# Layer-1 gate weight combinations formed on the fly, with the fourth fusion, the spatial bias and the fused-weight sums rescheduled

A Trainium2 kernel in Tile, reviewed for correctness before it was run.

## The reference

~~~python
import jax, jax.numpy as jnp
from jax import lax
import numpy as np
D_MODEL = 1024
BATCH = 1
SEQ = 2048
DEPTH = 2
GRID_W = 64
CTX_LEN = 256
N_MIXERS = 3
NORM_EPS = 1e-6
A_WIDTH = 2 * D_MODEL
A_CHUNK = 128
A_GROUPS = 8
B_WIDTH = 2 * D_MODEL
B_WINDOWS = (2, 4, 8, 16)
B_GROUP_W = B_WIDTH // len(B_WINDOWS)
C_HEAD_DIM = 64
C_Q_HEADS = D_MODEL // C_HEAD_DIM
C_KV_HEADS = C_Q_HEADS // 4
C_GROUP = C_Q_HEADS // C_KV_HEADS
C_QW = C_Q_HEADS * C_HEAD_DIM
C_KVW = C_KV_HEADS * C_HEAD_DIM
C_WINDOW = 128
C_BLOCK = 128
ROPE_THETA = 10000.0
kernel_name = 'hybrid_gmlp_pool_swa_prefix_dit'
def _rmsnorm(x, g):
    xf = x.astype(jnp.float32)
    y = xf * lax.rsqrt(jnp.mean(xf * xf, axis=-1, keepdims=True) + NORM_EPS)
    return (y * g.astype(jnp.float32)).astype(x.dtype)
def _layernorm(x, g, b):
    xf = x.astype(jnp.float32)
    mu = jnp.mean(xf, axis=-1, keepdims=True)
    var = jnp.mean(jnp.square(xf - mu), axis=-1, keepdims=True)
    y = (xf - mu) * lax.rsqrt(var + NORM_EPS) * g.astype(jnp.float32) + b.astype(jnp.float32)
    return y.astype(x.dtype)
def _chunk_gmlp(h, w_in, vn_g, vn_b, w_s, b_s, w_out):
    bn, L, _ = h.shape
    u, v, gate = jnp.split(h @ w_in, 3, axis=-1)
    u = jax.nn.gelu(u)
    v = _layernorm(jax.nn.gelu(v), vn_g, vn_b)
    vc = v.reshape(bn, L // A_CHUNK, A_CHUNK, A_GROUPS, A_WIDTH // A_GROUPS)
    s = jnp.einsum('gpq,bnqgc->bnpgc', w_s, vc) + b_s.T[None, None, :, :, None]
    y = u * s.reshape(bn, L, A_WIDTH)
    return (y * jax.nn.silu(gate)) @ w_out
def _centred_mean(p, w):
    bn, L, ch = p.shape
    cs = jnp.concatenate([jnp.zeros((bn, 1, ch), jnp.float32),
                          jnp.cumsum(p.astype(jnp.float32), axis=1)], axis=1)
    t = jnp.arange(L)
    lo = jnp.clip(t - w // 2, 0, L)
    hi = jnp.clip(t + w // 2, 0, L)
    cnt = (hi - lo).astype(jnp.float32)
    return ((cs[:, hi] - cs[:, lo]) / cnt[None, :, None]).astype(p.dtype)
def _multiscale_pool(h, w_in, w_grp, scale, w_out):
    p, gate = jnp.split(h @ w_in, 2, axis=-1)
    groups = jnp.split(p, len(B_WINDOWS), axis=-1)
    pooled = jnp.stack([_centred_mean(g, w) - g for g, w in zip(groups, B_WINDOWS)], axis=2)
    mixed = jnp.einsum('blgc,gcd->blgd', pooled, w_grp).reshape(h.shape[0], h.shape[1], B_WIDTH) * scale
    return (mixed * jax.nn.silu(gate)) @ w_out
def _axial_rope_tables(rows):
    row = jnp.repeat(jnp.arange(rows), GRID_W).astype(jnp.float32)
    col = jnp.tile(jnp.arange(GRID_W), rows).astype(jnp.float32)
    n_freq = C_HEAD_DIM // 4
    inv = ROPE_THETA ** (-jnp.arange(n_freq, dtype=jnp.float32) / n_freq)
    ang = jnp.concatenate([row[:, None] * inv, col[:, None] * inv], axis=-1)
    return jnp.cos(ang), jnp.sin(ang)
def _apply_rope(x, cos, sin):
    shp = (1, cos.shape[0]) + (1,) * (x.ndim - 3) + (cos.shape[1],)
    c = cos.reshape(shp)
    s = sin.reshape(shp)
    x1, x2 = jnp.split(x.astype(jnp.float32), 2, axis=-1)
    return jnp.concatenate([x1 * c - x2 * s, x2 * c + x1 * s], axis=-1).astype(x.dtype)
def _heads_q(t):
    return t.reshape(t.shape[:2] + (C_KV_HEADS, C_GROUP, C_HEAD_DIM))
def _heads_kv(t):
    return t.reshape(t.shape[:2] + (C_KV_HEADS, C_HEAD_DIM))
def _banded_attention(q, k, v, kc, vc, sink):
    bn, S = q.shape[:2]
    lc = kc.shape[1]
    nb = S // C_BLOCK
    span = C_BLOCK + 2 * C_WINDOW
    pad = ((0, 0), (C_WINDOW, C_WINDOW), (0, 0), (0, 0))
    kp = jnp.pad(k, pad)
    vp = jnp.pad(v, pad)
    scale = C_HEAD_DIM ** -0.5
    rel = jnp.arange(C_BLOCK)[:, None] + C_WINDOW - jnp.arange(span)[None, :]
    band = jnp.abs(rel) <= C_WINDOW
    sink_b = sink.astype(jnp.float32).reshape(C_KV_HEADS, C_GROUP)[None, :, :, None, None]
    neg = jnp.finfo(jnp.float32).min
    def one_block(n):
        start = n * C_BLOCK
        qb = lax.dynamic_slice_in_dim(q, start, C_BLOCK, axis=1)
        kb = lax.dynamic_slice_in_dim(kp, start, span, axis=1)
        vb = lax.dynamic_slice_in_dim(vp, start, span, axis=1)
        kpos = start - C_WINDOW + jnp.arange(span)
        valid = band & ((kpos >= 0) & (kpos < S))[None, :]
        s_loc = jnp.einsum('bqkgd,bskd->bkgqs', qb, kb).astype(jnp.float32) * scale
        s_loc = jnp.where(valid, s_loc, neg)
        s_ctx = jnp.einsum('bqkgd,bskd->bkgqs', qb, kc).astype(jnp.float32) * scale
        s_snk = jnp.broadcast_to(sink_b, s_loc.shape[:-1] + (1,))
        p = jax.nn.softmax(jnp.concatenate([s_loc, s_ctx, s_snk], axis=-1), axis=-1)
        p_loc = p[..., :span].astype(v.dtype)
        p_ctx = p[..., span:span + lc].astype(v.dtype)
        return (jnp.einsum('bkgqs,bskd->bqkgd', p_loc, vb)
                + jnp.einsum('bkgqs,bskd->bqkgd', p_ctx, vc))
    outs = lax.map(one_block, jnp.arange(nb))
    return jnp.moveaxis(outs, 0, 1).reshape(bn, S, C_QW)
def _context_attention(qc, kc, vc, sink):
    scale = C_HEAD_DIM ** -0.5
    s = jnp.einsum('bqkgd,bskd->bkgqs', qc, kc).astype(jnp.float32) * scale
    sink_b = sink.astype(jnp.float32).reshape(C_KV_HEADS, C_GROUP)[None, :, :, None, None]
    s = jnp.concatenate([s, jnp.broadcast_to(sink_b, s.shape[:-1] + (1,))], axis=-1)
    p = jax.nn.softmax(s, axis=-1)[..., :-1].astype(vc.dtype)
    o = jnp.einsum('bkgqs,bskd->bqkgd', p, vc)
    return o.reshape(qc.shape[0], qc.shape[1], C_QW)
def _n_of_kind(kind):
    return len(range(kind, DEPTH, N_MIXERS))
def setup_inputs(seed: int = 0) -> dict:
    key = jax.random.key(seed)
    ks = iter(jax.random.split(key, 32))
    nrm = lambda shape, s: jax.random.normal(next(ks), shape, jnp.float32) * s
    nA, nB, nC = _n_of_kind(0), _n_of_kind(1), _n_of_kind(2)
    D = D_MODEL
    return {
        'x': nrm((BATCH, SEQ, D), 1.0),
        'c': nrm((BATCH, D), 1.0),
        'ctx': nrm((BATCH, CTX_LEN, D), 1.0),
        'c_ctx': nrm((D,), 1.0),
        'ada_w': nrm((DEPTH, D, 3 * D), 0.5 * D ** -0.5),
        'ada_b': nrm((DEPTH, 3 * D), 0.02),
        'norm_g': 1.0 + nrm((DEPTH, D), 0.02),
        'final_g': 1.0 + nrm((D,), 0.02),
        'gmlp_w_in': nrm((nA, D, 3 * A_WIDTH), D ** -0.5),
        'gmlp_vnorm_g': 1.0 + nrm((nA, A_WIDTH), 0.02),
        'gmlp_vnorm_b': nrm((nA, A_WIDTH), 0.02),
        'gmlp_w_s': nrm((nA, A_GROUPS, A_CHUNK, A_CHUNK), A_CHUNK ** -0.5),
        'gmlp_b_s': 1.0 + nrm((nA, A_GROUPS, A_CHUNK), 0.02),
        'gmlp_w_out': nrm((nA, A_WIDTH, D), A_WIDTH ** -0.5),
        'pool_w_in': nrm((nB, D, 2 * B_WIDTH), D ** -0.5),
        'pool_w_grp': nrm((nB, len(B_WINDOWS), B_GROUP_W, B_GROUP_W), B_GROUP_W ** -0.5),
        'pool_scale': 1.0 + nrm((nB, B_WIDTH), 0.1),
        'pool_w_out': nrm((nB, B_WIDTH, D), B_WIDTH ** -0.5),
        'attn_w_in': nrm((nC, D, 2 * C_QW + 2 * C_KVW), D ** -0.5),
        'attn_sink': nrm((nC, C_Q_HEADS), 1.0),
        'attn_w_out': nrm((nC, C_QW, D), C_QW ** -0.5),
    }
def reference(x, c, ctx, c_ctx, ada_w, ada_b, norm_g, final_g,
              gmlp_w_in, gmlp_vnorm_g, gmlp_vnorm_b, gmlp_w_s, gmlp_b_s, gmlp_w_out,
              pool_w_in, pool_w_grp, pool_scale, pool_w_out,
              attn_w_in, attn_sink, attn_w_out):
    ROWS = x.shape[1] // GRID_W
    cos, sin = _axial_rope_tables(ROWS)
    cond_lat = jax.nn.silu(c.astype(jnp.float32))
    cond_ctx = jax.nn.silu(c_ctx.astype(jnp.float32))
    for i in range(DEPTH):
        kind = i % N_MIXERS
        j = i // N_MIXERS
        ctx_out = any(l % N_MIXERS == 2 for l in range(i + 1, DEPTH))
        ctx_in = ctx_out or kind == 2
        shift, scale, gate = jnp.split((cond_lat @ ada_w[i] + ada_b[i]).astype(x.dtype), 3, axis=-1)
        h = _rmsnorm(x, norm_g[i]) * (1 + scale[:, None]) + shift[:, None]
        if ctx_in:
            shift_c, scale_c, gate_c = jnp.split((cond_ctx @ ada_w[i] + ada_b[i]).astype(ctx.dtype), 3, axis=-1)
            hc = _rmsnorm(ctx, norm_g[i]) * (1 + scale_c) + shift_c
        if kind == 0:
            args = (gmlp_w_in[j], gmlp_vnorm_g[j], gmlp_vnorm_b[j], gmlp_w_s[j], gmlp_b_s[j], gmlp_w_out[j])
            y = _chunk_gmlp(h, *args)
            if ctx_out:
                yc = _chunk_gmlp(hc, *args)
        elif kind == 1:
            args = (pool_w_in[j], pool_w_grp[j], pool_scale[j], pool_w_out[j])
            y = _multiscale_pool(h, *args)
            if ctx_out:
                yc = _multiscale_pool(hc, *args)
        else:
            w_in = attn_w_in[j]
            q, k, v, g_att = jnp.split(h @ w_in, [C_QW, C_QW + C_KVW, C_QW + 2 * C_KVW], axis=-1)
            q = _apply_rope(_heads_q(q), cos, sin)
            k = _apply_rope(_heads_kv(k), cos, sin)
            v = _heads_kv(v)
            kc, vc = jnp.split(hc @ w_in[:, C_QW:C_QW + 2 * C_KVW], 2, axis=-1)
            kc = _heads_kv(kc)
            vc = _heads_kv(vc)
            o = _banded_attention(q, k, v, kc, vc, attn_sink[j])
            y = (o * jax.nn.silu(g_att)) @ attn_w_out[j]
            if ctx_out:
                qc = _heads_q(hc @ w_in[:, :C_QW])
                gc = hc @ w_in[:, C_QW + 2 * C_KVW:]
                yc = (_context_attention(qc, kc, vc, attn_sink[j]) * jax.nn.silu(gc)) @ attn_w_out[j]
        x = x + gate[:, None] * y
        if ctx_out:
            ctx = ctx + gate_c * yc
    return _rmsnorm(x, final_g)
_first_inputs = setup_inputs
def setup_inputs(seed=0):
    import zlib
    import numpy as np
    out = dict(_first_inputs(seed))
    spreads = {}
    factors = {'ada_b': 2.738,
     'norm_g': 6.745,
     'final_g': 2.871,
     'gmlp_vnorm_g': 8.0,
     'gmlp_vnorm_b': 8.0,
     'gmlp_b_s': 8.0,
     'pool_scale': 3.297}
    for name, (base, spread) in spreads.items():
        noise = np.random.default_rng([zlib.crc32(name.encode()), seed]).standard_normal(out[name].shape)
        drawn = base * np.exp(spread * noise) if base else spread * noise
        out[name] = __import__('jax').numpy.asarray(drawn.astype(out[name].dtype))
    for name, factor in factors.items():
        out[name] = (out[name] * factor).astype(out[name].dtype)
    return out
_narrow_inputs = setup_inputs
def setup_inputs(seed=0):
    out = dict(_narrow_inputs(seed))
    wider = {'final_g': 3.37, 'gmlp_vnorm_g': 4.19, 'gmlp_vnorm_b': 4.3, 'gmlp_b_s': 4.42}
    for name, times in wider.items():
        mean = out[name].mean()
        out[name] = (mean + times * (out[name] - mean)).astype(out[name].dtype)
    return out
_drawn_inputs = setup_inputs
def setup_inputs(seed=0):
    import zlib
    import numpy as np
    out = dict(_drawn_inputs(seed))
    spreads = {}
    factors = {}
    for name, (base, spread) in spreads.items():
        noise = np.random.default_rng([zlib.crc32(name.encode()), seed]).standard_normal(out[name].shape)
        drawn = base * np.exp(spread * noise) if base else spread * noise
        out[name] = __import__('jax').numpy.asarray(drawn.astype(out[name].dtype))
    for name, factor in factors.items():
        out[name] = (out[name] * factor).astype(out[name].dtype)
    return out
~~~

## The kernel before

This version passed the check below.

Parts that the change does not touch are left out, as marked.

~~~python
from collections import deque
from contextlib import ExitStack
from functools import partial
import numpy as np
import concourse.bass as bass
import concourse.tile as tile
from concourse import mybir
from concourse.masks import make_identity
from concourse._compat import with_exitstack
F32 = mybir.dt.float32
F32R = mybir.dt.float32r
AF = mybir.ActivationFunctionType
ALU = mybir.AluOpType
P = 128
D = 1024
L = 2048
KD = D // P
NC = 16
TB = 512
W2 = 2 * TB
WIN = (2, 4, 8, 16)
EPS = 1e-6
SMALL = (("c", KD), ("ada_b0", 24), ("ada_b1", 24), ("norm_g0", KD), ("norm_g1", KD),
         ("vn_g", NC), ("vn_b", NC), ("pool_scale", NC), ("final_g", KD))
NPAIR = 9
LAST = ((W2 - 8, 388), (W2 + 380, 388), (W2 + 768, 256))
class Stream:
    LEAD = 4
    def __init__(self):
        self.jobs, self.ready, self.loaded, self.made, self.ahead = [], {}, 0, 0, 3
    def add(self, *jobs):
        self.jobs.extend(jobs)
        return list(range(len(self.jobs) - len(jobs), len(self.jobs)))
    def make(self, n=1):
        for _ in range(n):
            while self.loaded < min(len(self.jobs), self.made + 1 + self.LEAD):
                load = self.jobs[self.loaded][0]
                if load is not None:
                    load()
                self.loaded += 1
            if self.made < len(self.jobs):
                self.ready[self.made] = self.jobs[self.made][1]()
                self.made += 1
    def get(self, i):
        self.make(max(0, i + self.ahead + 1 - self.made))
        return self.ready[i]
@with_exitstack
def hybrid_kernel(ctx: ExitStack, tc: tile.TileContext, a: dict):
    nc = tc.nc
    cst = ctx.enter_context(tc.tile_pool(name="cst", bufs=1))
    big = ctx.enter_context(tc.tile_pool(name="big", bufs=1))
    pair_pool = ctx.enter_context(tc.tile_pool(name="pair", bufs=NPAIR))
    sp = ctx.enter_context(tc.tile_pool(name="sp", bufs=2))
    ps = ctx.enter_context(tc.tile_pool(name="ps", bufs=8, space=bass.MemoryType.PSUM))
    dram = ctx.enter_context(tc.tile_pool(name="dram", bufs=1, space=bass.MemoryType.DRAM))
    wf_d = dram.tile([8, 2, P, 2, 4, P], F32, name="wf_d")
    t_d = dram.tile([2, 8, 2, P, W2], F32, name="t_d")
    x1_d = dram.tile([KD, P, L], F32, name="x1_d")
    x2_d = dram.tile([KD, P, W2], F32, name="x2_d")
    v_d = dram.tile([2, 8, P, 8, 2 * P], F32, name="v_d")
    y_d = dram.tile([NC, P, L], F32, name="y_d")
    y1_d = dram.tile([NC, P, L], F32, name="y1_d")
    bt_d = dram.tile([8, P, 2 * P], F32, name="bt_d")
    BIG = {"A": 6, "V": 4, "Q": 2, "X": 2}
    def bigtile(tag, dtype=F32R, name="big"):
        return big.tile([P, W2 * 2], dtype, name=name, tag=tag, bufs=BIG[tag])
    wk = None
    WK = {}
    def work(tag, width=512):
        return wk.tile([P, WK[tag][0]], F32, name=tag, tag=tag, bufs=WK[tag][1])[:, 0:width]
    def bank(name="ps"):
        return ps.tile([P, 512], F32, name=name, tag="ps")
    def part(pair, *idx):
        return tuple(t[idx] for t in pair)
    every = slice(None)
    def mm3(out, w, x, first, last, onto=False):
        nc.tensor.matmul(out, w[0], x[0], start=first and not onto, stop=False, skip_group_check=onto)
        nc.tensor.matmul(out, w[0], x[1], start=False, stop=False, skip_group_check=onto)
        nc.tensor.matmul(out, w[1], x[0], start=False, stop=last, skip_group_check=onto)
    def put(pair, src):
        nc.scalar.copy(pair[0], src)
        nc.vector.tensor_sub(pair[1], src, pair[0].bitcast(F32))
    side = deque()
    def do_side(n=1000):
        for _ in range(min(n, len(side))):
            side.popleft()()
    st = Stream()
    def st_load(dst, src):
        st.last = nc.sync.dma_start(dst, src).ins
    def load(dst, src):
        with tc.issue_after(st.last):
            nc.sync.dma_start(dst, src)
    def new_pair():
        return (pair_pool.tile([P, 512], F32R, name="whi", tag="whi"),
                pair_pool.tile([P, 512], F32R, name="wlo", tag="wlo"))
    RAW = {}
    def raw_tile():
        return RAW["pool"].tile([P, W2], F32, name="raw", tag="raw")
    def split(src):
        p = new_pair()
        put(p, src)
        return p
    def half_jobs(src, step=W2):
        box = []
        def load():
            box.append(raw_tile())
            for o in range(0, W2, step):
                st_load(box[0][:, o:o + step], src()[:, o:o + step])
        return (load, lambda: split(box[0][:, 0:512])), (None, lambda: split(box[0][:, 512:W2]))
    def halves(src, step=W2):
        return st.add(*half_jobs(src, step))
    ORDER = (1, 2, 4, 6, 7, 5, 3)
    def unit_jobs(q):
        m = {}
        def load():
            r1, r2 = r = [raw_tile(), raw_tile()]
            for kh in range(2):
                st_load(r[kh], q(kh))
            m["b"] = r1[:, 0:512], r1[:, 512:W2], r2[:, 0:512], r2[:, 512:W2]
        def j1():
            return split(m["b"][0])
        def j2():
            return split(m["b"][2])
        def j4():
            b11, b12, b21, b22 = m["b"]
            nc.vector.tensor_sub(b11, b12, b11)
            m["t2"] = work("t2")
            nc.vector.tensor_sub(m["t2"], b22, b11)
            nc.vector.tensor_sub(b21, b21, m["t2"])
            return split(b21)
        def j7():
            b11, b12, b21, b22 = m["b"]
            nc.vector.tensor_sub(b12, b22, b12)
            return split(b12)
        return [(load, j1), (None, j2), (None, j4), (None, lambda: split(m["t2"])), (None, j7),
                (None, lambda: split(m["b"][0])), (None, lambda: split(m["b"][3]))]
    def unit_jobs_made(m, c, q):
        src = ((q, 0, 0), (q, 1, 0), (t_d, 1, 0), (t_d, 1, 1), (t_d, 0, 1), (t_d, 0, 0), (q, 1, 1))
        jobs, box = [], []
        for i, (t, kh, nh) in enumerate(src):
            o = (i % 2) * 512
            def load(i=i, o=o, t=t, kh=kh, nh=nh):
                if i % 2 == 0:
                    box.append(raw_tile())
                src = t_d[m, c, kh] if t is t_d else q(kh)
                st_load(box[-1][:, o:o + 512], src[:, nh * 512:nh * 512 + 512])
            jobs.append((load, lambda i=i, o=o: split(box[i // 2][:, o:o + 512])))
        return jobs
    def two_units(u, g, mixed):
        n = 3 if mixed else len(ORDER)
        i = st.add(*u[:n], *g[:n], *u[n:], *g[n:])
        m = len(ORDER) + n
        return dict(zip(ORDER, i[:n] + i[2 * n:m])), dict(zip(ORDER, i[n:2 * n] + i[m:]))
    def wf(c, kh):
        return wf_d[c, kh].rearrange("p h k n -> p (h k n)")
    def half_job(src):
        box = []
        def load():
            box.append(raw_tile()[:, 0:512])
            st_load(box[0], src())
        return st.add((load, lambda: split(box[0])))[0]
    def fusion_jobs(g):
        rhs, lhs = [], [[], []]
        for kh in range(2):
            for cc in range(4):
                if kh == 0 and cc % 2 == 0:
                    rhs += halves(lambda cc=cc: a["pool_grp"][g, cc // 2], 512 if g == 0 and cc == 0 else W2)
                lhs[kh].append(half_job(lambda kh=kh, cc=cc: a["pool_wpT"][g, cc, :, kh * 512:kh * 512 + 512]))
        return rhs, lhs
    VORDER = (1, 2, 6, 7, 5, 3, 4)
    def v_jobs():
        out = []
        for n in range(2):
            row, low, last = [None] * 4, [None] * 4, [None] * 4
            both = []
            def first(k, n=n, row=row):
                def load():
                    r = raw_tile()
                    st_load(r, a["g_wv"][n, k])
                    row[k] = r[:, 0:512], r[:, 512:W2]
                return load, lambda: split(row[k][0])
            def second(k, n=n, low=low, both=both):
# ... lines 183 to 188 left out
            def sixth(k, n=n, row=row, low=low, last=last):
                def load():
                    last[k] = work("s")
                    st_load(last[k], a["g_wv"][n, k + 4, :, 512:W2])
                def make():
                    b11, b12 = row[k]
                    nc.vector.tensor_sub(b11, b12, b11)
                    t2 = work("t2")
                    nc.vector.tensor_sub(t2, last[k], b11)
                    nc.vector.tensor_sub(low[k], low[k], t2)
                    return split(t2)
                return load, make
            def seventh(k, row=row, last=last):
                def make():
                    b12 = row[k][1]
                    nc.vector.tensor_sub(b12, last[k], b12)
                    return split(b12)
                return None, make
            made = {1: first, 2: second, 6: sixth, 7: seventh,
                    5: lambda k, row=row: (None, lambda: split(row[k][0])),
                    3: lambda k, last=last: (None, lambda: split(last[k])),
                    4: lambda k, low=low: (None, lambda: split(low[k]))}
            out.append({pn: st.add(*[made[pn](k) for k in range(4)]) for pn in VORDER})
        return out
    def ug_jobs():
        return [two_units(unit_jobs(lambda kh, c=c: a["g_wu"][c, kh]), unit_jobs(lambda kh, c=c: a["g_wg"][c, kh]), False)
                for c in range(8)]
    def y0_job(c, b):
# ... lines 217 to 221 left out
    def c_jobs(y, w):
        jobs = []
        for c in range(0, NC, 2):
            h = [half_jobs(lambda c=c: w[c]) for c in (c, c + 1)]
            i = st.add(y(c), h[0][0], y(c + 1), h[1][0], h[0][1], h[1][1])
            jobs.append(((i[0], i[2]), (i[1], i[3]), (i[4], i[5])))
        return jobs
    def c0_jobs(b):
        return c_jobs(lambda c: y0_job(c, b), a["g_wo"])
    def y1_job(c, t0, n, pair):
        box = []
        def load():
            box.append(work("g", n))
            st_load(box[0], y1_d[c, :, t0:t0 + n])
        def make():
            p = pair()
            put(p, box[0])
            return p
        return load, make
    def c1_jobs(t0, n):
        return c_jobs(lambda c: y1_job(c, t0, n, lambda: part(new_pair(), every, slice(0, n))), a["p_wo"])
    def c2_jobs(t0, n):
        held = []
        def y(c):
            def pair():
                if c % 4 == 0:
                    tag = ("V", "V", "Q", "X")[c // 4]
                    held.append((bigtile(tag), bigtile(tag)))
                return part(held[c // 4], every, slice((c % 4) * 512, (c % 4) * 512 + n))
            return st.add(y1_job(c, t0, n, pair))
        def w(c, h):
            return [half_job(lambda: a["p_wo"][c][:, h * 512:h * 512 + 512])]
        ys, ws = [], [[], []]
        for c in range(NC):
            ys += y(c)
            ws[0] += w(c, 0)
        for c in range(NC):
            ws[1] += w(c, 1)
        return ys, ws
    jf = [fusion_jobs(g) for g in range(4)]
    jv, jug, jc0 = [], [], []
    for b in (0, 2):
        jv.append(v_jobs())
        jug.append(ug_jobs())
        jc0 += [c0_jobs(b), c0_jobs(b + 1)]
    def pg_jobs():
        return [two_units(unit_jobs_made(0, c, partial(wf, c)),
                          unit_jobs_made(1, c, lambda kh, c=c: a["p_wg"][c, kh]), False) for c in range(8)]
    FIRST = ((0, 508), (508, 508))
    jpg = [pg_jobs()]
    jc1 = [c1_jobs(*s) for s in FIRST]
    jpg.append(pg_jobs())
    jc2 = [c2_jobs(*s) for s in LAST]
    l0_stack = ExitStack()
    RAW["pool"] = l0_stack.enter_context(tc.tile_pool(name="raw0", bufs=6))
    wk = l0_stack.enter_context(tc.tile_pool(name="wk0", bufs=1))
    WK.update(g=(512, 9), s=(512, 4), th=(512, 1), t2=(512, 2), ra=(512, 1), x=(512, 2), bw=(3 * P, 1))
    st.ahead = 4
    st.get(0)
    smalls = cst.tile([P, sum(w for _, w in SMALL)], F32, name="smalls")
    nc.gpsimd.dma_start(smalls, a["smalls"])
    small, o = {}, 0
    for name, w in SMALL:
        small[name] = smalls[:, o:o + w]
        o += w
    c_sb, vg, vb, psc, fg = (small[n] for n in ("c", "vn_g", "vn_b", "pool_scale", "final_g"))
    ada_b = [small[f"ada_b{i}"] for i in range(2)]
    norm_g = [small[f"norm_g{i}"] for i in range(2)]
    ident = cst.tile([P, P], F32, name="ident")
    make_identity(nc, ident)
    ones = cst.tile([P, P], F32, name="ones")
    nc.gpsimd.memset(ones, 1.0)
    nhalf = cst.tile([P, 8], F32, name="nhalf")
    nc.gpsimd.memset(nhalf, -0.5)
    for t in (vg, vb, psc):
        nc.gpsimd.tensor_scalar_mul(t, t, 0.5)
    warm = bank("warm")
    for i in range(10):
        nc.tensor.matmul(warm[:, 0:P], ones, ones, start=True, stop=True)
    th8 = cst.tile([P, KD], F32, name="th8")
    nc.scalar.activation(th8, c_sb, AF.Tanh, scale=0.5)
    cond = cst.tile([P, KD], F32, name="cond")
    nc.vector.scalar_tensor_tensor(cond, th8, 1.0, c_sb, ALU.add, ALU.mult)
    nc.vector.tensor_scalar_mul(cond, cond, 0.5)
    mod = [cst.tile([P, 24], F32, name=f"mod{i}") for i in range(2)]
    acol = [cst.tile([P, KD], F32, name=f"acol{i}") for i in range(2)]
    def ahead(n, fetch, places=2):
        got = []
        def get(i):
            while len(got) < min(n, i + 1 + places):
                got.append(fetch(len(got)))
            return got[i]
        return get
    def ada_steps(i, g0, ng, raw, acc_tile):
        box = []
        cols = slice(g0 * P, (g0 + ng) * P)
        def fetch(k):
            r = raw()[:, 0:ng * P]
            load(r, a["ada_w"][i, k, :, cols])
            return r
        row = ahead(KD, fetch, 1)
        def step(k):
            if k == 0:
# ... lines 325 to 327 left out
            if k == 0:
                nc.vector.tensor_scalar_mul(acc, r, cond[:, 0:1])
            else:
                nc.vector.scalar_tensor_tensor(acc, r, cond[:, k:k + 1], acc, ALU.mult, ALU.add)
        def last():
            acc = box[0]
            pm = bank("pm")
            for m in range(ng):
                nc.tensor.matmul(pm[:, m:m + 1], acc[:, m * P:(m + 1) * P], ones[:, 0:1], start=True, stop=True)
            s = slice(g0, g0 + ng)
            nc.vector.tensor_add(mod[i][:, s], pm[:, 0:ng], ada_b[i][:, s])
# ... lines 339 to 351 left out
    class Rms:
# ... lines 353 to 363 left out
        def root(self):
# ... lines 365 to 370 left out
            msq = sp.tile([P, 4], F32, name="msq")
            self.r = sp.tile([P, 4], F32, name="r0")
            tmp = sp.tile([P, 4], F32, name="r1")
# ... lines 374 to 386 left out
        def spread(self, keep=False):
# ... lines 388 to 395 left out
            self.out = sp.tile([P, 512], F32, name="rrow", tag="rrow", bufs=2)[:, 0:n]
# ... lines 397 to 403 left out
    def src1(b):
        return lambda d: x1_d[d, :, b * TB:(b + 1) * TB]
    def fetched_rms(src, n, acc, sq, wait=0, kept=None):
        rms = Rms(n, acc, sq)
        def fetch(d):
            x = work(sq if kept is None else "g", n)
            load(x, src(d))
# ... lines 411 to 424 left out
    QN = {"A11": "A", "A12": "A", "A22": "A", "S1": "V", "S3": "V", "S2": "Q", "S4": "X"}
    class Rows:
        def __init__(self, i, src, rms):
            self.i, self.src, self.rms, self.q = i, src, rms, {}
        def quarter(self, name, k):
# ... lines 430 to 432 left out
            return part(self.q[name], every, slice(k * 512, k * 512 + 512))
        def fetch(self, half, d, tile_of):
            x = tile_of()
            load(x, self.src[half](d))
# ... lines 437 to 448 left out
        def sum_steps(self, tile_of):
            xs = {}
            def fetch(k):
                xs[k] = [self.fetch(h, kh * 4 + k, tile_of) for h in range(2) for kh in range(2)]
            def mods(k):
# ... lines 454 to 470 left out
            def three(k):
                h11, h12, h21, s = xs[k]
                nc.vector.tensor_sub(h12, h12, s)
                put(self.quarter("S4", k), h12)
            return [partial(fetch, 0)] + [partial(f, k) for k in range(4) for f in (mods, one, two, three)]
        def rest_steps(self, rows, others):
            xs = {}
            def one(k):
                xs[k] = others[k], others[4 + k]
                for kh, x in enumerate(xs[k]):
                    self.modulate(1, kh * 4 + k, x)
                put(self.quarter("A22", k), xs[k][1])
            def two(k):
# ... lines 484 to 492 left out
            def four(k):
# ... lines 494 to 498 left out
                put(self.quarter("S4", k), t)
            return ([partial(f, k) for k in range(4) for f in (one, two, three)],
                    [partial(four, k) for k in range(4)])
        def operand(self, name):
            return [self.quarter(name, k) for k in range(4)]
    NAME = {1: "A11", 6: "S2", 2: "A12", 7: "S3", 4: "A22", 5: "S1", 3: "S4"}
    def unit(rows, idx, dest, done):
        o11, o12, o21, o22 = dest
        held = []
        def step(pn, pace=1):
            w = st.get(idx[pn])
            x = rows.operand(NAME[pn])
            b = bank("pu")
            for k in range(4):
                mm3(b, part(w, every, slice(k * P, (k + 1) * P)), x[k], k == 0, k == 3)
# ... lines 514 to 522 left out
            elif pn == 7:
                nc.vector.tensor_add(o22, o12, b)
                nc.vector.tensor_add(o21, o22, held[0])
                done(2)
            elif pn == 5:
                nc.vector.tensor_add(o22, o22, b)
                nc.vector.tensor_add(o12, o12, b)
                done(3)
            else:
                nc.vector.tensor_add(o12, o12, b)
                done(1)
            do_side(pace)
        return step
    def fuse(g):
        for kh in range(2):
            pf = [bank("pf") for _ in range(4)]
            for cc in range(4):
                x = st.get(rhs_lhs(g)[0][cc])
                w = st.get(rhs_lhs(g)[1][kh][cc])
                for k in range(4):
                    mm3(pf[k], part(w, every, slice(k * P, (k + 1) * P)), x, cc == 0, cc == 3)
                do_side((1, 2, 2, 3)[g])
            for kk in range(4):
                t = work("t2")
                nc.scalar.copy(t, pf[kk])
                nc.gpsimd.dma_start(
                    wf_d[(g % 2) * 4:(g % 2) * 4 + 4, kh, :, g // 2, kk, :].rearrange("j p n -> p j n"),
                    t.rearrange("p (j n) -> p j n", j=4))
    def rhs_lhs(g):
        return jf[g]
    def sum_quarters(m, c, q):
        box = []
        def fetch():
            for kh in range(2):
                for o in (0, 512):
                    box.append(work(("x", "x", "ra", "th")[len(box)]))
                    load(box[-1], q(kh)[:, o:o + 512])
        def sums():
            b11, b12, b21, b22 = box
            nc.vector.tensor_sub(b11, b12, b11)
            nc.vector.tensor_sub(b12, b22, b12)
            nc.vector.tensor_sub(b22, b22, b11)
            nc.vector.tensor_sub(b21, b21, b22)
            for j in range(4):
                nc.gpsimd.dma_start(t_d[m, c, j // 2, :, (j % 2) * 512:(j % 2) * 512 + 512], box[j])
        return [fetch, sums]
    def spaced(jobs):
        return [g for fetch, sums in jobs for g in (fetch, rest, sums, rest)]
    def rest():
        pass
    xbig, xb = [], []
    def row_start(d):
        if d == len(xb):
            if d % 4 == 0:
                xbig.append(bigtile("X", F32, "xb"))
            xb.append(xbig[-1][:, (d % 4) * 512:(d % 4) * 512 + 512])
            load(xb[d], src0(0)(d))
        return xb[d]
    def bias_steps():
        box = []
        def fetch():
            box.append(bigtile("V", F32, "bt"))
            for q in range(2):
                box.extend((work("s"), work("s")))
                load(box[-2], a["w_sT"][:, q * 512:q * 512 + 512])
                load(box[-1], a["b_s"][:, q * 512:q * 512 + 512].broadcast_to([P, 512]))
        def make():
            bt = box[0]
            for q in range(2):
                wsT, bsb = box[2 * q + 1:2 * q + 3]
                nc.gpsimd.tensor_scalar_mul(bsb, bsb, 0.5)
                pw = bank("pw")
                nc.tensor.matmul(pw, ones, wsT, start=True, stop=True)
                for g in range(4 * q, 4 * q + 4):
                    for c in (2 * g, 2 * g + 1):
                        nc.vector.scalar_tensor_tensor(
                            bt[:, c * P:(c + 1) * P], pw[:, (g % 4) * P:(g % 4 + 1) * P], vb[:, c:c + 1],
                            bsb[:, (g % 4) * P:(g % 4 + 1) * P], ALU.mult, ALU.add)
            nc.gpsimd.dma_start(bt_d.rearrange("g p n -> p g n"), bt.rearrange("p (g n) -> p g n", g=8))
        return [fetch, make]
    rms0 = [Rms(TB, "ra", "x")]
    ada = ada_steps(0, 0, 16, lambda: bigtile("V", F32, "araw"), lambda: bigtile("V", F32, "aacc"))
    rs = rms0[0].steps(row_start)
    rows = Rows(0, [src0(0), src0(1)], rms0)
    others = []
    rms, steps = fetched_rms(src0(1), TB, "ra", "x", 2, others)
    rms0.append(rms)
    side.extend([ada[0], rs[0], rs[1], ada[1], rs[2], rest, ada[2], rs[3], rs[4], ada[3], rs[5], rest, ada[4], rs[6], rs[7], rest, ada[5],
                 rest, ada[6], rs[8], rest, ada[7], rs[9], rest, ada[8], rs[10], ada[9]])
    halfs = rows.half_steps(0, xb)
    two_ways = deque(steps)
    for f in halfs:
        side.append(f)
        for _ in range(2):
            if two_ways:
                side.append(two_ways.popleft())
    side.extend(two_ways)
    late = rows.rest_steps(xb, others)
    side.extend(bias_steps() + late[0])
    for g in range(4):
        fuse(g)
    while len(side) > 9:
        do_side(1)
    def v_phase(pb, rows):
        st.ahead = 0
        bst = sp.tile([P, 8, 4, 6], F32, name="bst", tag="bst", bufs=1)
        def finish(i, n, t, src):
            nc.scalar.activation(t, src, AF.Gelu_apprx_tanh)
            nc.vector.bn_stats(bst[:, i, n, :], t)
            nc.gpsimd.dma_start(v_d[pb, 2 * n:2 * n + 2, :, i, :].rearrange("c p n -> p c n"),
                                t.rearrange("p (c n) -> p c n", c=2))
        for n in range(2):
            pa = [bank("pa") for _ in range(4)]
            pv = {}
            o = {}
            for pn in VORDER:
                idx, x = jv[pb][n][pn], rows.operand(NAME[pn])
                for t in range(4):
                    if pn in (1, 6, 7, 4):
                        p, onto = pa[t], pn != 1
                    else:
                        onto = pn == 3
                        if not onto:
                            pv[t] = bank("pv")
                        p = pv[t]
                    for k in range(4):
                        mm3(p, part(x[k], every, slice(t * P, (t + 1) * P)), st.get(idx[k]), k == 0, k == 3, onto)
                    st.make()
                    if pn in (1, 6, 5):
                        o[t, pn] = work("g")
# ... lines 653 to 664 left out
                    if pn == 5:
                        nc.vector.tensor_add(o[t, 5], o[t, 5], pa[t])
                        finish(4 + t, 2 * n + 1, o[t, 5], o[t, 5])
                    do_side(2 if n == 0 and pn < 3 else 1)
        mv = sp.tile([P, 8, 2], F32, name="mv", tag="mv", bufs=1)
        for i in range(8):
            nc.vector.bn_aggr(mv[:, i, :], bst[:, i].rearrange("p a b -> p (a b)"))
        ve, rs, rt, sh = (sp.tile([P, 8], F32, name=nm, tag=nm, bufs=1) for nm in ("ve", "rs", "rt", "sh"))
        nc.vector.tensor_scalar_add(ve, mv[:, :, 1], EPS)
        rsqrt(rs, ve, rt)
        nc.vector.scalar_tensor_tensor(sh, mv[:, :, 0], -1.0, rs, ALU.mult, ALU.mult)
        return mv, rs, sh
    def spatial(pb, stats):
        mv, rs, sh = stats
        box = {}
        def fetch(c):
            bw = work("bw", 3 * P)
            load(bw[:, 0:P], a["w_sT"][:, c * P:(c + 1) * P])
            load(bw[:, P:3 * P], bt_d[c])
            vt = []
            for h in range(2):
# ... lines 686 to 695 left out
        def mix(c):
            bw, vt = box.pop(c)
            out = {}
            for h in range(2):
                for j in range(2):
# ... lines 701 to 705 left out
                    nc.vector.scalar_tensor_tensor(
                        s.rearrange("p (t m) -> p t m", t=4), p.rearrange("p (t m) -> p t m", t=4),
                        vg[:, 2 * c + j:2 * c + j + 1],
                        bw[:, P + j * P:2 * P + j * P].rearrange("p (o m) -> p o m", o=1).broadcast_to([P, 4, P]),
                        ALU.mult, ALU.add)
                    out[2 * h + j] = s
            return out
        return fetch, normalise, mix
    def b_phase0(bb, rows, stats):
        st.ahead = 4
        fetch, normalise, mix = spatial(bb, stats)
        fetch(0)
        normalise(0)
        for c in range(8):
# ... lines 720 to 728 left out
            def gate(j):
                cc, t0 = 2 * c + j % 2, bb * W2 + (j // 2) * TB
                s, th = ss[j], work("th")
                nc.scalar.activation(th, gt[j], AF.Tanh, scale=0.5)
                nc.vector.scalar_tensor_tensor(th, th, 1.0, gt[j], ALU.add, ALU.mult)
                nc.vector.tensor_mul(s, s, th)
                nc.gpsimd.dma_start(y_d[cc, :, t0:t0 + TB], s)
            g = unit(rows, jug[bb][c][1], gt, gate)
            for i, pn in enumerate(ORDER):
                g(pn)
                if c < 7 and i == 0:
                    fetch(c + 1)
                if c < 7 and i == 3:
                    normalise(c + 1)
        do_side()
    def residual(d, x, po, gate, turns=True):
        g = gate[:, 16 + d:17 + d]
        if d % 2 == 0 or not turns:
            nc.vector.scalar_tensor_tensor(x, po, g, x, ALU.mult, ALU.add)
        else:
            t = work("th", x.shape[1])
            nc.scalar.activation(t, po, AF.Copy, scale=g)
            nc.vector.tensor_add(x, x, t)
    def c_phase(jobs, t0, n, x_src, gate, tag, store):
        st.ahead = 4
        po = []
        pace = (len(side) + NC - 5) // (NC - 4)
        def fetch(d):
            x = work("x" if d % 4 < 2 else tag, n)
            load(x, x_src[d, :, t0:t0 + n])
            return x
        row = ahead(KD, fetch, 4)
        for c2, (iy, *iw) in enumerate(jobs):
            for d in range(KD):
                if c2 == 0:
                    po.append(bank("po"))
                for j in range(2):
                    w, y = st.get(iw[d // 4][j]), st.get(iy[j])
                    mm3(po[d][:, 0:n], part(w, every, slice((d % 4) * P, (d % 4 + 1) * P)), y,
                        c2 + j == 0, c2 + j == NC // 2)
                if d % 4 == 3:
                    do_side(pace)
            if c2 == NC // 2 - 2:
                row(0)
        for d in range(KD):
            x = row(d)
            residual(d, x, po[d][:, 0:n], gate)
            nc.gpsimd.dma_start(store[d, :, t0:t0 + n], x)
    def c_phase0(b):
        c_phase(jc0[b], b * TB, TB, a["xT"], mod[0], "s", x1_d)
    tsum = [sum_quarters(1, c, lambda kh, c=c: a["p_wg"][c, kh]) for c in range(8)]
    tsum += [sum_quarters(0, c, partial(wf, c)) for c in range(8)]
    side.extend(late[1] + spaced(tsum[0:9]))
    stats = v_phase(0, rows)
    do_side()
    rms0 = []
    for b in (2, 3):
        rms, steps = fetched_rms(src0(b), TB, "ra", "x", 5)
        rms0.append(rms)
        side.extend(steps)
    side.extend(ada_late(0, 16, 20) + ada_late(1, 0, 4, 8))
    b_phase0(0, rows, stats)
    rows = Rows(0, [src0(2), src0(3)], rms0)
    sums = rows.sum_steps(lambda: work("g"))
    side.extend(sums[:9])
    c_phase0(0)
    side.extend(sums[9:])
    c_phase0(1)
    do_side()
    side.extend(spaced(tsum[9:]))
    stats = v_phase(1, rows)
    do_side()
    rms1 = []
    for b in (0, 1):
        rms, steps = fetched_rms(src1(b), TB, "ra", "x", 8)
        rms1.append(rms)
        side.extend(steps)
    side.extend(ada_late(1, 12, 16, 20))
    b_phase0(1, rows, stats)
    rows = Rows(1, [src1(0), src1(1)], rms1)
    sums = rows.sum_steps(lambda: work("g"))
    side.extend(sums[:9])
    c_phase0(2)
    side.extend(sums[9:])
    c_phase0(3)
    do_side()
    l0_stack.close()
    RAW["pool"] = ctx.enter_context(tc.tile_pool(name="raw1", bufs=4))
    wk = ctx.enter_context(tc.tile_pool(name="wk1", bufs=1))
    WK.update(pc=(1048, 4), sw=(1048, 2), g=(512, 6), th=(512, 1), ra=(512, 1), x=(512, 3))
    cst1 = ctx.enter_context(tc.tile_pool(name="cst1", bufs=1))
    keep = cst1.tile([P, NC, 16], F32, name="keep")
    keep_g = cst1.tile([P, NC, 8], F32, name="keep_g")
    edge_l = cst1.tile([P, 4, 8], F32, name="edge_l")
    edge_r = cst1.tile([P, 4, 8], F32, name="edge_r")
    for i, w in enumerate(WIN):
        for t in range(w // 2):
            nc.gpsimd.memset(edge_l[:, i, t:t + 1], w / (t + w // 2))
        for t in range(w // 2 - 1):
            nc.gpsimd.memset(edge_r[:, i, t:t + 1], w / (w - 1 - t))
    def pool_steps(bb, c, pc):
        lo, no = (16, W2 - 8) if bb == 0 else (8, W2 + 8)
        gi = c // 4
        win = WIN[gi]
        box = [pc, 1, lo - win // 2 + 1, lo + no + win // 2 - 1]
        steps = []
        def add():
            cur, width, a0, a1 = box
            dst = work("sw", 1048)
            if width == 1:
                nc.vector.tensor_add(dst[:, a0:a1], cur[:, a0 - 1:a1 - 1], cur[:, a0:a1])
            else:
                hh = width // 2
                a0, a1 = a0 + hh, a1 - hh
                nc.vector.tensor_add(dst[:, a0:a1], cur[:, a0 - hh:a1 - hh], cur[:, a0 + hh:a1 + hh])
            box[:] = [dst, 2 * width, a0, a1]
        def last():
# ... lines 846 to 848 left out
            elif win > 2:
                e, m = lo + no, win // 2 - 1
                nc.vector.tensor_mul(cur[:, e - m:e], cur[:, e - m:e], edge_r[:, gi, :m])
            mx = pc[:, lo:lo + no]
            nc.vector.scalar_tensor_tensor(mx, cur[:, lo:lo + no], 1.0 / win, mx, ALU.mult, ALU.subtract)
        w = 1
        while w < win:
            steps.append(add)
            w *= 2
        return steps + [last]
    def gated(bb, c, pc, g1, g2):
        s, y = psc[:, c:c + 1], pc[:, 16:W2 + 16]
        n2 = TB - 8 if bb == 0 else TB
        nc.vector.scalar_tensor_tensor(y[:, 0:TB], y[:, 0:TB], s, g1, ALU.mult, ALU.mult)
        nc.vector.scalar_tensor_tensor(y[:, TB:TB + n2], y[:, TB:TB + n2], s, g2[:, 0:n2], ALU.mult, ALU.mult)
        if bb == 0:
            nc.gpsimd.tensor_copy(keep_g[:, c, :], g2[:, n2:TB])
            nc.gpsimd.dma_start(y1_d[c, :, 0:W2 - 8], pc[:, 16:W2 + 8])
        else:
            e = pc[:, 8:16]
            nc.vector.scalar_tensor_tensor(e, e, s, keep_g[:, c, :], ALU.mult, ALU.mult)
            nc.gpsimd.dma_start(y1_d[c, :, W2 - 8:L], pc[:, 8:W2 + 16])
    def b_phase1(bb, rows):
        st.ahead = 4
        for c in range(8):
            pcs = [work("pc", 1048) for _ in range(2)]
            for pc, cc in zip(pcs, (c, c + 8)):
                if bb == 0:
                    nc.gpsimd.memset(pc[:, 0:16], 0.0)
                else:
                    nc.gpsimd.tensor_copy(pc[:, 0:16], keep[:, cc, :])
                    nc.gpsimd.memset(pc[:, 1040:1048], 0.0)
            dest = [pcs[j % 2][:, 16 + (j // 2) * TB:16 + (j // 2) * TB + TB] for j in range(4)]
            def pooled(j):
                if j == 1 or j == 2:
                    i = j % 2
                    cc = c + 8 * i
                    if bb == 0:
                        nc.gpsimd.tensor_copy(keep[:, cc, :], pcs[i][:, 1024:1040])
                    side.extendleft(reversed(pool_steps(bb, cc, pcs[i])))
            u = unit(rows, jpg[bb][c][0], dest, pooled)
# ... lines 890 to 924 left out
    def final_steps(t0, n):
        src = lambda d: x2_d[d, :, t0:t0 + n]
        rms, steps = fetched_rms(src, n, "ra", "x", 5)
        def fetch(d):
            x = work("x", n)
            load(x, src(d))
# ... lines 931 to 993 left out
def kernel(**inputs):
# ... lines 995 to 1001 left out
    for name, v in _layouts({k: _np.asarray(v) for k, v in inputs.items()}).items():
        v = _np.ascontiguousarray(v)
        arrays[f"in_{name}"] = v
        aps[name] = nc.dram_tensor(f"in_{name}", v.shape, _mybir.dt.from_np(v.dtype), kind="ExternalInput").ap()
    aps["out"] = nc.dram_tensor("out_0", (KD, P, L), F32, kind="ExternalOutput").ap()
# ... lines 1007 to 1012 left out
~~~

## The change

The change stops storing Strassen sums of the layer-1 gate weights in DRAM. `unit_jobs` now forms them in SBUF as the weights stream in, and `t_d` keeps only the sums of the fused weights. That frees side work in the first V phase, so the fourth fusion moves between the first gated phase and its output projection, and the spatial bias is built inside the V phase from small work tiles. Side fetches move to the gpsimd DMA queue, and one layer-1 `x` buffer is traded for a `t2` buffer.

~~~diff
--- before.py
+++ after.py
@@ -53,9 +53,9 @@
     sp = ctx.enter_context(tc.tile_pool(name="sp", bufs=2))
     ps = ctx.enter_context(tc.tile_pool(name="ps", bufs=8, space=bass.MemoryType.PSUM))
     dram = ctx.enter_context(tc.tile_pool(name="dram", bufs=1, space=bass.MemoryType.DRAM))
     wf_d = dram.tile([8, 2, P, 2, 4, P], F32, name="wf_d")
-    t_d = dram.tile([2, 8, 2, P, W2], F32, name="t_d")
+    t_d = dram.tile([8, 2, P, W2], F32, name="t_d")
     x1_d = dram.tile([KD, P, L], F32, name="x1_d")
     x2_d = dram.tile([KD, P, W2], F32, name="x2_d")
     v_d = dram.tile([2, 8, P, 8, 2 * P], F32, name="v_d")
     y_d = dram.tile([NC, P, L], F32, name="y_d")
@@ -133,17 +133,17 @@
             nc.vector.tensor_sub(b12, b22, b12)
             return split(b12)
         return [(load, j1), (None, j2), (None, j4), (None, lambda: split(m["t2"])), (None, j7),
                 (None, lambda: split(m["b"][0])), (None, lambda: split(m["b"][3]))]
-    def unit_jobs_made(m, c, q):
+    def unit_jobs_made(c, q):
         src = ((q, 0, 0), (q, 1, 0), (t_d, 1, 0), (t_d, 1, 1), (t_d, 0, 1), (t_d, 0, 0), (q, 1, 1))
         jobs, box = [], []
         for i, (t, kh, nh) in enumerate(src):
             o = (i % 2) * 512
             def load(i=i, o=o, t=t, kh=kh, nh=nh):
                 if i % 2 == 0:
                     box.append(raw_tile())
-                src = t_d[m, c, kh] if t is t_d else q(kh)
+                src = t_d[c, kh] if t is t_d else q(kh)
                 st_load(box[-1][:, o:o + 512], src[:, nh * 512:nh * 512 + 512])
             jobs.append((load, lambda i=i, o=o: split(box[i // 2][:, o:o + 512])))
         return jobs
     def two_units(u, g, mixed):
@@ -257,17 +257,19 @@
             ws[0] += w(c, 0)
         for c in range(NC):
             ws[1] += w(c, 1)
         return ys, ws
-    jf = [fusion_jobs(g) for g in range(4)]
+    jf = [fusion_jobs(g) for g in range(3)]
     jv, jug, jc0 = [], [], []
     for b in (0, 2):
         jv.append(v_jobs())
         jug.append(ug_jobs())
+        if b == 0:
+            jf.append(fusion_jobs(3))
         jc0 += [c0_jobs(b), c0_jobs(b + 1)]
     def pg_jobs():
-        return [two_units(unit_jobs_made(0, c, partial(wf, c)),
-                          unit_jobs_made(1, c, lambda kh, c=c: a["p_wg"][c, kh]), False) for c in range(8)]
+        return [two_units(unit_jobs_made(c, partial(wf, c)),
+                          unit_jobs(lambda kh, c=c: a["p_wg"][c, kh]), False) for c in range(8)]
     FIRST = ((0, 508), (508, 508))
     jpg = [pg_jobs()]
     jc1 = [c1_jobs(*s) for s in FIRST]
     jpg.append(pg_jobs())
@@ -540,35 +542,35 @@
                 x = st.get(rhs_lhs(g)[0][cc])
                 w = st.get(rhs_lhs(g)[1][kh][cc])
                 for k in range(4):
                     mm3(pf[k], part(w, every, slice(k * P, (k + 1) * P)), x, cc == 0, cc == 3)
-                do_side((1, 2, 2, 3)[g])
+                do_side((2, 3, 3, 2)[g])
             for kk in range(4):
                 t = work("t2")
                 nc.scalar.copy(t, pf[kk])
                 nc.gpsimd.dma_start(
                     wf_d[(g % 2) * 4:(g % 2) * 4 + 4, kh, :, g // 2, kk, :].rearrange("j p n -> p j n"),
                     t.rearrange("p (j n) -> p j n", j=4))
     def rhs_lhs(g):
         return jf[g]
-    def sum_quarters(m, c, q):
+    def sum_quarters(c, q):
         box = []
         def fetch():
             for kh in range(2):
                 for o in (0, 512):
                     box.append(work(("x", "x", "ra", "th")[len(box)]))
-                    load(box[-1], q(kh)[:, o:o + 512])
+                    nc.gpsimd.dma_start(box[-1], q(kh)[:, o:o + 512])
         def sums():
             b11, b12, b21, b22 = box
             nc.vector.tensor_sub(b11, b12, b11)
             nc.vector.tensor_sub(b12, b22, b12)
             nc.vector.tensor_sub(b22, b22, b11)
             nc.vector.tensor_sub(b21, b21, b22)
             for j in range(4):
-                nc.gpsimd.dma_start(t_d[m, c, j // 2, :, (j % 2) * 512:(j % 2) * 512 + 512], box[j])
+                nc.gpsimd.dma_start(t_d[c, j // 2, :, (j % 2) * 512:(j % 2) * 512 + 512], box[j])
         return [fetch, sums]
     def spaced(jobs):
-        return [g for fetch, sums in jobs for g in (fetch, rest, sums, rest)]
+        return [g for fetch, sums in jobs for g in (fetch, rest, rest, rest, sums, rest, rest)]
     def rest():
         pass
     xbig, xb = [], []
     def row_start(d):
@@ -579,28 +581,27 @@
             load(xb[d], src0(0)(d))
         return xb[d]
     def bias_steps():
         box = []
-        def fetch():
-            box.append(bigtile("V", F32, "bt"))
-            for q in range(2):
-                box.extend((work("s"), work("s")))
-                load(box[-2], a["w_sT"][:, q * 512:q * 512 + 512])
-                load(box[-1], a["b_s"][:, q * 512:q * 512 + 512].broadcast_to([P, 512]))
-        def make():
-            bt = box[0]
-            for q in range(2):
-                wsT, bsb = box[2 * q + 1:2 * q + 3]
-                nc.gpsimd.tensor_scalar_mul(bsb, bsb, 0.5)
-                pw = bank("pw")
-                nc.tensor.matmul(pw, ones, wsT, start=True, stop=True)
-                for g in range(4 * q, 4 * q + 4):
-                    for c in (2 * g, 2 * g + 1):
+        def fetch(q):
+            box[:] = [work(tag) for tag in ("x", "x", "ra", "th")]
+            nc.gpsimd.dma_start(box[2], a["w_sT"][:, q * 512:q * 512 + 512])
+            nc.gpsimd.dma_start(box[3], a["b_s"][:, q * 512:q * 512 + 512].broadcast_to([P, 512]))
+        def make(q):
+            wsT, bsb = box[2:]
+            nc.scalar.activation(bsb, bsb, AF.Copy, scale=0.5)
+            pw = bank("pw")
+            nc.tensor.matmul(pw, ones, wsT, start=True, stop=True)
+            for i in range(2):
+                for g in range(2):
+                    for h in range(2):
+                        c, o = 2 * (4 * q + 2 * i + g) + h, (2 * i + g) * P
                         nc.vector.scalar_tensor_tensor(
-                            bt[:, c * P:(c + 1) * P], pw[:, (g % 4) * P:(g % 4 + 1) * P], vb[:, c:c + 1],
-                            bsb[:, (g % 4) * P:(g % 4 + 1) * P], ALU.mult, ALU.add)
-            nc.gpsimd.dma_start(bt_d.rearrange("g p n -> p g n"), bt.rearrange("p (g n) -> p g n", g=8))
-        return [fetch, make]
+                            box[i][:, (2 * g + h) * P:(2 * g + h + 1) * P], pw[:, o:o + P], vb[:, c:c + 1],
+                            bsb[:, o:o + P], ALU.mult, ALU.add)
+                nc.gpsimd.dma_start(bt_d[4 * q + 2 * i:4 * q + 2 * i + 2].rearrange("g p n -> p g n"),
+                                    box[i].rearrange("p (g n) -> p g n", g=2))
+        return [f for q in range(2) for f in (partial(fetch, q), rest, rest, partial(make, q), rest, rest)]
     rms0 = [Rms(TB, "ra", "x")]
     ada = ada_steps(0, 0, 16, lambda: bigtile("V", F32, "araw"), lambda: bigtile("V", F32, "aacc"))
     rs = rms0[0].steps(row_start)
     rows = Rows(0, [src0(0), src0(1)], rms0)
@@ -617,10 +618,10 @@
             if two_ways:
                 side.append(two_ways.popleft())
     side.extend(two_ways)
     late = rows.rest_steps(xb, others)
-    side.extend(bias_steps() + late[0])
-    for g in range(4):
+    side.extend(late[0])
+    for g in range(3):
         fuse(g)
     while len(side) > 9:
         do_side(1)
     def v_phase(pb, rows):
@@ -775,11 +776,10 @@
             residual(d, x, po[d][:, 0:n], gate)
             nc.gpsimd.dma_start(store[d, :, t0:t0 + n], x)
     def c_phase0(b):
         c_phase(jc0[b], b * TB, TB, a["xT"], mod[0], "s", x1_d)
-    tsum = [sum_quarters(1, c, lambda kh, c=c: a["p_wg"][c, kh]) for c in range(8)]
-    tsum += [sum_quarters(0, c, partial(wf, c)) for c in range(8)]
-    side.extend(late[1] + spaced(tsum[0:9]))
+    tsum = [sum_quarters(c, partial(wf, c)) for c in range(8)]
+    side.extend(late[1] + bias_steps())
     stats = v_phase(0, rows)
     do_side()
     rms0 = []
     for b in (2, 3):
@@ -790,13 +790,14 @@
     b_phase0(0, rows, stats)
     rows = Rows(0, [src0(2), src0(3)], rms0)
     sums = rows.sum_steps(lambda: work("g"))
     side.extend(sums[:9])
+    fuse(3)
     c_phase0(0)
     side.extend(sums[9:])
     c_phase0(1)
     do_side()
-    side.extend(spaced(tsum[9:]))
+    side.extend(spaced(tsum))
     stats = v_phase(1, rows)
     do_side()
     rms1 = []
     for b in (0, 1):
@@ -814,9 +815,9 @@
     do_side()
     l0_stack.close()
     RAW["pool"] = ctx.enter_context(tc.tile_pool(name="raw1", bufs=4))
     wk = ctx.enter_context(tc.tile_pool(name="wk1", bufs=1))
-    WK.update(pc=(1048, 4), sw=(1048, 2), g=(512, 6), th=(512, 1), ra=(512, 1), x=(512, 3))
+    WK.update(pc=(1048, 4), sw=(1048, 2), g=(512, 6), th=(512, 1), ra=(512, 1), x=(512, 2), t2=(512, 1))
     cst1 = ctx.enter_context(tc.tile_pool(name="cst1", bufs=1))
     keep = cst1.tile([P, NC, 16], F32, name="keep")
     keep_g = cst1.tile([P, NC, 8], F32, name="keep_g")
     edge_l = cst1.tile([P, 4, 8], F32, name="edge_l")
~~~

## The check

The check is the build for the chip, then a run in the instruction-level simulator with its race detector on. The run must end, and the outputs must be finite and agree with the reference within bounds. The ways it can end:

A. it passes
B. a data race: two accesses to the same memory (SBUF, PSUM or DRAM) that nothing orders, a PSUM bank conflict among them
C. a semaphore race: a wait that different increments can meet, or an increment or clear that is not ordered with a wait and can change what the wait sees
D. deadlock or hang: instructions wait on each other for ever, whether the build finds the cycle, the simulator stops, or the run times out
E. NaN or inf turns up in an output or on the way
F. wrong values: finite, but they differ from the reference by more than the check allows
G. a read of memory that was never written or still holds another tile's data, or an access out of bounds
H. the build refuses the kernel: no space, an operand or instruction that the hardware rules do not allow, or a check of the builder such as low-precision accumulation
I. the chip stops the program with an error

## The review, before the run

**Stream order.** The jobs now run fusion 0–2, V, u/g, fusion 3, c0, c0, and so on. The calls match: `fuse(3)` stands between `b_phase0(0, ...)` and `c_phase0(0)`, and `jf.append(fusion_jobs(3))` gives it index 3.

Inside a fuse, four rhs pairs stay live, plus one lhs and `st.ahead = 4`, which makes 9 = `NPAIR`. The earlier fuses fit the same way. raw0 needs at most about 5 of its 6 tiles at the new seams: G1, G2, r, l, l going in, and five single tiles going out.

**Side counts.** The three early fuses run 8·(2+3+3) = 64 steps, equal to the old 8·(1+2+2+3). The `while len(side) > 9` loop then finds only two `late[0]` steps and does nothing. `spaced(tsum)` is 56 steps against 64 offered in `v_phase(1)`, and a full `do_side()` follows.

`fuse(3)` offers 16 side steps for `sums[:9]`. After it `pace` is 11//12 = 0, which is harmless.

**Bias.** `v_phase(0)` starts with 2+4+12 steps. `make(0)` is step 9 and `make(1)` is step 15, counted from 0, both in pn 2. At `make(0)` at most one `pv` bank is taken, by `make(1)` the pn 2 `pv` banks can drain, and pn 5 has not begun, so `pw` has a bank beside the four `pa`.

The indices agree with the old layout: c = 2(4q+2i+g)+h and o = (2i+g)·P, stored at `bt_d[4q+2i+g]`, column h·P. ACT Copy with scale 0.5 is exact. `x, x, ra, th` have no other taker between fetch and make. `do_side()` emits everything before the `bt_d` loads.

**Sums.** `sum_quarters` stores T1, T3, T4, T2 where `unit_jobs_made` reads them. `unit_jobs` computes the same four fp32 differences in ORDER. All `wf_d` writes are emitted before `spaced(tsum)`, and Tile orders DRAM tiles.

**raw1, 4 buffers.** With LEAD 4, making job 3 of a u unit wants U(2,3), U(4,5), U(6), G1 and G2, which is five tiles. G2 waits only for split 3, which does not depend on it. G1 and G2 live until jobs 12 and 13; making job 12 needs G1, G2 and two new tiles, which is exactly 4. `t2` with one buffer is written at job 9 and its last reader is job 10's split.

**`x` from 3 to 2.** Layer 0 runs `fetched_rms` and `c_phase` with two. An extra load waits for an earlier row's release, which does not need that load. The layer-1 tail is not shown; a phase there holding three `x` tiles at once would hang.

**Least trusted: `l0_stack.close()`.** The last get of `c_phase0(3)` makes gate/unit jobs 0–3 and loads through job 7. Job 7 is now the first `unit_jobs` load, so both G tiles come from raw0. They are read and rewritten after the close, until job 13. Job 9 takes `work("t2")` from wk1.

If a new pool had to wait for every tile of the closed pool under its range, `t2` would wait for G and G for `t2`, and the build would report a cycle.

If the wait goes by the bytes under each tile, it is safe. `raw0` spans 24 KiB, while `t2` lies behind raw1 (16 KiB), `pc` (about 16.4 KiB) and probably `sw`, over finished wk0 tiles. A `pc` over a G slot is no cycle either: job 13's split needs only the pair freed by job 4's matmul, and five products fit in eight banks unevacuated.

The old version already used raw0 tiles after the close. Job 8 even wrote into one, so late accesses are counted. None of those accesses needed a wk1 tile, however, so the old pass does not settle the `t2` case.

**Space and numerics.** wk1 keeps its total size and `t_d` shrinks. The values are the same fp32 arithmetic.

Chances: A 0.51, B 0.03, C 0.01, D 0.36, E 0.01, F 0.02, G 0.03, H 0.03, I 0.00.
Forecast: A

## The result

The version deadlocked.

~~~text
DeadlockException: Deadlock detected!
Tile pu_13183 (needed by I-13184, InstMatmult from kernel.py::77) is waiting for a slot of tag 'ps' of pool 'ps' (bufs=8); all of that tag's slots are held by pu_12998, pu_13020, pu_13040, pu_13061, pu_13083, pu_13109, pu_13132, pu_13159.
If the tiles on a line above must be live at the same time, raise bufs= for their tag or give some of them another tag.
  line 1008, in kernel: with _tile.TileContext(nc) as tc:
~~~

## The repair

A later version passed the same check. Against the failing version:

~~~diff
--- before.py
+++ after.py
@@ -21,30 +21,31 @@
 WIN = (2, 4, 8, 16)
 EPS = 1e-6
 SMALL = (("c", KD), ("ada_b0", 24), ("ada_b1", 24), ("norm_g0", KD), ("norm_g1", KD),
          ("vn_g", NC), ("vn_b", NC), ("pool_scale", NC), ("final_g", KD))
 NPAIR = 9
 LAST = ((W2 - 8, 388), (W2 + 380, 388), (W2 + 768, 256))
 class Stream:
     LEAD = 4
     def __init__(self):
-        self.jobs, self.ready, self.loaded, self.made, self.ahead = [], {}, 0, 0, 3
+        self.jobs, self.ready, self.loaded, self.made, self.ahead, self.end = [], {}, 0, 0, 3, 10 ** 6
     def add(self, *jobs):
         self.jobs.extend(jobs)
         return list(range(len(self.jobs) - len(jobs), len(self.jobs)))
     def make(self, n=1):
         for _ in range(n):
-            while self.loaded < min(len(self.jobs), self.made + 1 + self.LEAD):
+            n = min(len(self.jobs), self.end)
+            while self.loaded < min(n, self.made + 1 + self.LEAD):
                 load = self.jobs[self.loaded][0]
                 if load is not None:
                     load()
                 self.loaded += 1
-            if self.made < len(self.jobs):
+            if self.made < n:
                 self.ready[self.made] = self.jobs[self.made][1]()
                 self.made += 1
     def get(self, i):
         self.make(max(0, i + self.ahead + 1 - self.made))
         return self.ready[i]
 @with_exitstack
 def hybrid_kernel(ctx: ExitStack, tc: tile.TileContext, a: dict):
     nc = tc.nc
     cst = ctx.enter_context(tc.tile_pool(name="cst", bufs=1))
@@ -273,18 +274,19 @@
     jpg = [pg_jobs()]
     jc1 = [c1_jobs(*s) for s in FIRST]
     jpg.append(pg_jobs())
     jc2 = [c2_jobs(*s) for s in LAST]
     l0_stack = ExitStack()
     RAW["pool"] = l0_stack.enter_context(tc.tile_pool(name="raw0", bufs=6))
     wk = l0_stack.enter_context(tc.tile_pool(name="wk0", bufs=1))
     WK.update(g=(512, 9), s=(512, 4), th=(512, 1), t2=(512, 2), ra=(512, 1), x=(512, 2), bw=(3 * P, 1))
     st.ahead = 4
+    st.end = jpg[0][0][1][ORDER[0]]
     st.get(0)
     smalls = cst.tile([P, sum(w for _, w in SMALL)], F32, name="smalls")
     nc.gpsimd.dma_start(smalls, a["smalls"])
     small, o = {}, 0
     for name, w in SMALL:
         small[name] = smalls[:, o:o + w]
         o += w
     c_sb, vg, vb, psc, fg = (small[n] for n in ("c", "vn_g", "vn_b", "pool_scale", "final_g"))
     ada_b = [small[f"ada_b{i}"] for i in range(2)]
@@ -808,18 +810,19 @@
     b_phase0(1, rows, stats)
     rows = Rows(1, [src1(0), src1(1)], rms1)
     sums = rows.sum_steps(lambda: work("g"))
     side.extend(sums[:9])
     c_phase0(2)
     side.extend(sums[9:])
     c_phase0(3)
     do_side()
     l0_stack.close()
+    st.end = len(st.jobs)
     RAW["pool"] = ctx.enter_context(tc.tile_pool(name="raw1", bufs=4))
     wk = ctx.enter_context(tc.tile_pool(name="wk1", bufs=1))
     WK.update(pc=(1048, 4), sw=(1048, 2), g=(512, 6), th=(512, 1), ra=(512, 1), x=(512, 2), t2=(512, 1))
     cst1 = ctx.enter_context(tc.tile_pool(name="cst1", bufs=1))
     keep = cst1.tile([P, NC, 16], F32, name="keep")
     keep_g = cst1.tile([P, NC, 8], F32, name="keep_g")
     edge_l = cst1.tile([P, 4, 8], F32, name="edge_l")
     edge_r = cst1.tile([P, 4, 8], F32, name="edge_r")
     for i, w in enumerate(WIN):
~~~

## Which parts matter

Each of these was run through the same check:

- only the part of the repair at lines 30 to 30 (from `self.jobs, self.ready, self.loaded, self.made, self.ahead = [], {}, 0,`) of the failing version: deadlocked, as before
- only the part of the repair at lines 282 to 282 (from `st.get(0)`) of the failing version: deadlocked, as before
- only the part of the repair at lines 817 to 817 (from `RAW["pool"] = ctx.enter_context(tc.tile_pool(name="raw1", bufs=4))`) of the failing version: deadlocked, as before
- the repair without its part at lines 30 to 30 (from `self.jobs, self.ready, self.loaded, self.made, self.ahead = [], {}, 0,`) of the failing version: passed the check
- the repair without its part at lines 41 to 41 (from `if self.made < len(self.jobs):`) of the failing version: passed the check
- the repair without its part at lines 282 to 282 (from `st.get(0)`) of the failing version: deadlocked, as before

## Why

The fault is a cycle across `l0_stack.close()`. Stream jobs still hold tiles of the closed pool `raw0`, and to finish with them they need a tile of `wk1`, a pool opened after the close.

**Which jobs straddle the close.** Number the layer-1 jobs from 0. `two_units(..., False)` puts the fused-weight unit at jobs 0–6 and the gate unit at 7–13. The last `st.get` of `c_phase0(3)`, with `st.ahead = 4`, makes jobs 0–3. Making job 3 loads every job below 3 + 1 + `LEAD` = 8, so job 7 is loaded too.

Job 7 is now the first job of `unit_jobs`. Its load takes two raw tiles, G1 and G2, from `raw0`, and they stay in use until the split of job 13. Before the change, the raw tile opened by job 7 was finished at job 8, and nothing on that path took a `wk` tile.

**The cycle, in code order.** The G tiles are written before the close. After it, `wk` is rebound to `wk1`. `b_phase1` then writes the `pc` tiles, which come from `wk1`. Job 9 (`j4`) follows; it writes `m["t2"] = work("t2")`, also from `wk1`, while reading G. The last reads of G come at jobs 12 and 13. So `t2` evidently waits for G to be released, and G cannot be released until job 9 has written `t2`.

**Why the message names banks.** The `pc` tiles, which receive the products of the first unit, evidently wait as well, so nothing is evacuated. Seven products of the first unit and the first gate product make eight `pu` tiles. The ninth would be the second gate product, whose weights come from job 8. The eight holders precede the waiter in code. Their evacuations wait for room behind G, and G waits on job 9. The banks are where the jam shows, not its root: raising `bufs=` for `ps` would not free `t2`.

Pairs are not the block. With nine pairs, jobs 9 to 13 reuse those that the matmuls of the first five products free, and under this count those had been issued.

**The repair.** `st.end = jpg[0][0][1][ORDER[0]]` is the index of job 7. While it stands, the load loop stops after job 6, so G is loaded after the close, from `raw1`. The last user of `raw0` is then job 6, which needs no `wk1` tile. `st.end = len(st.jobs)` after the close lifts the limit. This removes the cycle and is a real cure.

**What the part runs decide.** Without the line that sets the limit, the deadlock stays. The initial `10 ** 6` is not needed, because the limit is set before the first `st.get`. The bound in `if self.made < n:` is not needed either, because making reaches only job 3 before the close. The cap in the load loop does the work; leaving it out was not run, nor was leaving out the line that lifts the limit.

`fuse(3)`, the bias steps, `sum_quarters` and the `wk1` sizes stay unchanged in the passing version, so none of them deadlocks by itself.

**Not settled.** No run shows whether a new pool waits for the whole closed range or only for the bytes under a tile. That `t2` closes the cycle follows by elimination. Taking `t2` from a pool outside the reused range was not run. Part of `b_phase1` is left out, so the mapping of the nine `pu` tiles to products is a count that fits, not a trace.

## On a chip

As built, nothing reaches a chip: the build stops at the exit of `TileContext`, as the message's line 1008 shows. The cycle is in Tile's placement of tiles, and nothing shown says what a program would do if it placed these tiles without the wait.

## The review in hindsight

The review found the cycle and chose another letter. Under "Least trusted" it wrote that "`t2` would wait for G and G for `t2`, and the build would report a cycle", gave D 0.36 and forecast A.

The step that went wrong is leaning on "If the wait goes by the bytes under each tile, it is safe", which rests on "`t2` lies behind raw1 (16 KiB), `pc` (about 16.4 KiB) and probably `sw`, over finished wk0 tiles". No line gives the order of tags inside `wk1` or the rule by which a new pool waits for a closed one, so the placement was assumed.

What the code does show was already in the review: G1 and G2 come from `raw0`, `j4` calls `work("t2")` after `wk` is rebound, and the earlier version needed no `wk1` tile to finish its `raw0` tiles. It said itself that "the old pass does not settle the `t2` case". With a dependency from the old pool onto the new one in plain sight and only a guessed address against it, D was the better reading.

Its argument that a `pc` over a G slot is no cycle holds by itself, but only if job 9 can run.

## What to carry to other kernels

When a pool is closed and another is opened in its space, list every tile of the old pool that is still read or written after the close, and check that nothing on the path to its last use takes a tile from the new pool. Prefetching moves allocations across such a seam, so count how far the look-ahead loads and repeat the count when a job type with longer-lived tiles replaces another. A deadlock message over PSUM banks may name only the place where work piled up: ask what the held banks' evacuations write to, and what that is waiting for.
